# A change to a kernel

A Trainium2 kernel in raw Bass. Each change is traced through the code before it is run; then its result is given, and at the end why.

## The inputs

From the reference program:

~~~python
D_MODEL = 1024
BATCH = 1
SEQ = 256
DEPTH = 1
CTX_LEN = 256
GRID_W = 64
D_CONV = 1024
CONV_W = 3
N_Q_HEADS = 8
N_KV_HEADS = 2
HEAD_DIM = 128
GROUP = N_Q_HEADS // N_KV_HEADS
ROPE_THETA = 10000.0
D_FF = 2816
Q_BLOCK = 128
EPS = 1e-6
N_MOD = 9
Q_W = N_Q_HEADS * HEAD_DIM
KV_W = N_KV_HEADS * HEAD_DIM
PIECE_WIDTHS = (D_CONV, D_CONV, D_CONV, Q_W, KV_W, KV_W, 2 * D_MODEL)
D_IN = int(sum(PIECE_WIDTHS))
SPLITS = tuple(int(s) for s in np.cumsum(PIECE_WIDTHS)[:-1])
N_HEADS = 8
HEAD_DIM_2 = 64
N_KV = 2
GROUP_2 = N_HEADS // N_KV
ROT_DIM = HEAD_DIM_2 // 4
ROPE_THETA_2 = 500000.0
CMP_BLOCK = 32
CMP_STRIDE = 16
CMP_HIDDEN = 4 * HEAD_DIM_2
SEL_BLOCK = 64
SEL_TOPK = 16
WINDOW = 512
N_NSA_BRANCHES = 3
ATTN_WIDTH = N_HEADS * HEAD_DIM_2
KV_WIDTH = N_KV * HEAD_DIM_2
POOL_WIDTH = 512
POOL_WINDOWS = (2, 4, 8, 16)
POOL_GROUP = POOL_WIDTH // len(POOL_WINDOWS)
D_FF_2 = 4 * D_MODEL
IN_WIDTH = sum(IN_SIZES)
NEG_INF = -1e30
FORCE_SCORE = 1e4
def setup_inputs(seed=0):
    out = dict(first_inputs(seed))
    for name, value in second_inputs(seed + 1).items():
        if name != "x":
            out[name + "_2"] = value
    return out
def setup_inputs(seed=0):
    import zlib
    import numpy as np
    out = dict(_drawn_inputs(seed))
    spreads = {}
    factors = {'ctx': 5.715,
     'norm1_g': 3.085,
     'norm3_g': 3.623,
     'q_norm_g': 8.0,
     'k_norm_g': 8.0,
     'cmp_pe_k_2': 64.0,
     'cmp_pe_v_2': 8.0}
    for name, (base, spread) in spreads.items():
        noise = np.random.default_rng([zlib.crc32(name.encode()), seed]).standard_normal(out[name].shape)
        drawn = base * np.exp(spread * noise) if base else spread * noise
        out[name] = __import__('jax').numpy.asarray(drawn.astype(out[name].dtype))
    for name, factor in factors.items():
        out[name] = (out[name] * factor).astype(out[name].dtype)
    return out
~~~

## The kernel

This version passes the check below. Parts that the changes do not touch are left out, as marked.

~~~python
import itertools
from contextlib import ExitStack
import concourse.bass as bass
from concourse import mybir
F32 = mybir.dt.float32
F32R = mybir.dt.float32r
ACT = mybir.ActivationFunctionType
ALU = mybir.AluOpType
AX_X = mybir.AxisListType.X
ds = bass.ds
P = 128
D = 1024
KD = D // P
S = 256
CTX = 256
NB = S + CTX
TT = S // P
# ... lines 18 to 20 left out
SLABS = (8, 8, 6)
# ... lines 22 to 25 left out
C_K = C_Q + HQ * HD
C_V = C_K + HKV * HD
C_GATE = C_V + HKV * HD
N_MOD = 9
MOD_TILES = N_MOD * KD
MOD_ORDER = (1, 0, 2, 3, 4, 5, 6, 7, 8)
# ... lines 32 to 39 stand in the diff
C2_KS = C2_KC + 2 * G2 * DH
C2_KW = C2_KS + 2 * G2 * DH
C2_GATE = C2_KC + 6 * G2 * DH
C2_POOL = C2_GATE + 3 * H2
C2_MERGE = C2_POOL + 512
CB, CS = 32, 16
# ... lines 46 to 58 left out
V_C, V_N1, V_N2, V_N3, V_F1, V_MIX, V_MLP, V_F2 = 0, *(KD * i for i in range(2, 9))
# ... lines 60 to 81 left out
LANDED = 16
def program(nc, a, out):
    with ExitStack() as ctx:
        def sb(name, shape, dt=F32):
            return ctx.enter_context(nc.sbuf_tensor(name, shape, dt))
        def sem(name):
            return ctx.enter_context(nc.semaphore(name))
# ... lines 89 to 95 left out
        h_hi = sb("h_hi", [P, KD, NB], F32R)
        h_lo = sb("h_lo", [P, KD, NB], F32R)
        sq = sb("sq", [P, KD, NB])
        s1 = sb("s1", [P, 2, NB])
        t1 = sb("t1", [P, 2, NB])
        scr = sb("scr", [P, 4 * D])
        cst = sb("cst", [P, K_END])
        ones = sb("ones", [P, P])
        vec = sb("vec", [P, V_END])
# ... lines 105 to 110 stand in the diff
        gate_half = sb("gate_half", [P, 2, KD, 2])
        var = sb("var", [P, 2 * TT])
        root = sb("root", [P, 32])
        rstd = sb("rstd", [P, 32])
        q_scale = sb("q_scale", [P, HQ * TT])
        q_cur = sb("q_cur", [P, 2, S])
# ... lines 117 to 135 left out
        ps_u = ctx.enter_context(nc.psum_tensor("ps_u", [P, 4, 512], F32))
        ps_a = ctx.enter_context(nc.psum_tensor("ps_a", [P, 4, 512], F32))
        sq_flat = sq[:].rearrange("p k n -> p (k n)")
        bm = vec[:, V_BM:V_BM + MOD_TILES]
        pec = vec[:, V_PE:V_END]
        wg = late_w[:, L_WG:L_POOL].rearrange("p (k m) -> p k m", k=KD)
# ... lines 142 to 147 stand in the diff
        q_rows = x[:, :, S:NB]
        k_all = sq[:, 0:2, :]
        v_feat = sq[:, 2:4, :]
        v_tok = sq_flat[:, 4 * NB:6 * NB].rearrange("p (k g d) -> p k g d", k=4, g=HKV)
        y_conv = scr[:, 4 * NB:8 * NB].rearrange("p (m n) -> p m n", m=KD)
        g_conv = wide_scr[:, 0, :].rearrange("p (m n) -> p m n", m=KD)
# ... lines 154 to 162 left out
        cmp_v = s1[:, 0, 0:CS * G2 * NC].rearrange("p (l g c) -> p l g c", l=CS, g=G2)
        cmp_in = (cmp_k, cmp_v)
        g_feat = s1[0:3 * H2, 1, 0:S]
        hid_rows = q_cur[0:G2 * NC, :, :]
        cmp_w = (wide_scr[:], sq[:].rearrange("p (c k) n -> p c (k n)", c=2))
        q2 = x[:, 0:4, S:NB]
        r_ff = q_cur[:, 0, :]
        gates2 = sq[:].rearrange("p m (a n) -> p m a n", a=2)
# ... lines 171 to 179 left out
        def segs(n):
            return [(0, slice(0, S))] if n == S else [(0, slice(0, S)), (1, slice(S, NB))]
# ... lines 182 to 185 left out
        late = sem("late_landed")
        raw_landed = [sem("raw_landed0"), sem("raw_landed1")]
        mod_landed = [sem(f"mod_landed{i}") for i in range(4)]
        cmp_landed = [sem("cmp_k_w_landed"), sem("cmp_v_w_landed")]
        h_ready = sem("w_hi_ready")
        l_ready = sem("w_lo_ready")
# ... lines 192 to 197 stand in the diff
        pad_ready = sem("silu_pad_ready")
        sq_ready = sem("squares_ready")
        sq_sums = sem("squares_summed")
        var_steps = sem("var_steps")
        stat_done = sem("stat_done")
        root_done = sem("root_done")
# ... lines 204 to 213 left out
        gate_ready = sem("gate_ready")
        silu_done = sem("silu_done")
        prod_done = sem("prod_done")
        hh_done = sem("h_hi_done")
# ... lines 218 to 295 left out
        def _(sp):
            def load(pr, k, kcs):
                sp.wait_ge(l_ready, 4 * pr + (2 * k + 2))
                cols = slice(0, kcs * 2 * P)
                sp.dma_start(raw[:, k % 2, cols], a["stream"][2 * pr + k, :, cols]).then_inc(raw_landed[k % 2], LANDED)
            def units(first, count, kcs=KD):
                with sp.Fori(0, count // 2) as p:
                    for j in range(2):
                        load(p, first + j, kcs)
                if count % 2:
                    load(0, first + count - 1, kcs)
            def run(first, end):
                units(first, end - first)
            def mod_load(u, slot):
                sp.dma_start(mod_slots[slot], a["mods"][u]).then_inc(mod_landed[slot], LANDED)
            for u in range(4):
                mod_load(u, u)
            load(0, 0, KD)
            for u in range(4, MOD_FRONT):
# ... lines 315 to 335 stand in the diff
                    ins = sp.dma_start(cmp_w[i][:, c, :], a["cmp_w"][2 * i + c])
                    ins.then_inc(cmp_landed[i], 16)
            run(FIRST["ffn2"], FIRST["ffn2"] + 4)
            sp.wait_ge(drained, FIRST["wout"] + 2)
            cmp_weights(0)
            run(FIRST["ffn2"] + 4, FIRST["kcvc"] - 4)
            units(FIRST["kcvc"] - 4, 4, SLABS[2])
            run(FIRST["kcvc"], FIRST["kcvc"] + 4)
            sp.wait_ge(xl_ready, 4 * KD)
            cmp_weights(1)
            run(FIRST["kcvc"] + 4, UNITS)
            for i in range(4):
                chunks = slice(2 * i, 2 * i + 2)
                sp.wait_ge(x_normed, 2 * i + 2)
                sp.dma_start(out[:, chunks, :], x[:, chunks, 0:S]).then_inc(stored, 16)
            sp.wait_ge(stored, 16 * 4)
        @block.gpsimd
        def _(pool):
            def sums(n, width):
                for kc in range(1, SUMMED):
# ... lines 356 to 358 left out
                    pool.tensor_tensor(sq[:, 0, 0:width], sq[:, 0, 0:width], sq[:, kc, 0:width], ALU.add).then_inc(sq_sums, 1)
            sums(0, NB)
            sums(1, NB)
            for g in range(HKV):
                with pool.Fori(0, 2) as p:
                    for j in range(2):
                        k = FIRST["conv"] + 4 * g + j
                        if j == 0:
                            pool.wait_ge(drained, FIRST["gates"] + 2 + GROUP * (g + 1))
# ... lines 368 to 371 left out
            def pool_group(i):
                w = POOLS[i]
                first = 7 * i
# ... lines 375 to 378 left out
                pool.wait_ge(pool_steps, first + 1)
                width, step = 1, 0
                bufs = (s1[:, 0, :], s1[:, 1, :])
                while width < w:
                    dst, lo = bufs[step % 2], 2 * width - 1
                    prev = p_pad if step == 0 else bufs[(step - 1) % 2]
                    ins = pool.tensor_tensor(dst[:, lo:PAD + S], prev[:, lo:PAD + S], prev[:, lo - width:PAD + S - width], ALU.add)
                    step += 1
                    ins.then_inc(pool_steps, 1)
                    pool.wait_ge(pool_steps, first + 1 + step)
# ... lines 389 to 391 left out
                pool.tensor_tensor(res[:, 0:PAD], sums_w[:, PAD:2 * PAD], cnt, ALU.mult)
                pool.tensor_scalar(res[:, PAD:S], sums_w[:, 2 * PAD:PAD + S], 1.0 / w, None, ALU.mult)\
                    .then_inc(pool_steps, 6 - step)
                pool.wait_ge(pool_steps, first + 7)
                pool.tensor_tensor(pooled[:, i, :], res[:, 0:S], pooled[:, i, :], ALU.subtract).then_inc(pooled_ready, 1)
# ... lines 397 to 408 left out
        def _(act):
# ... lines 410 to 413 left out
            def split(pr, k, half):
                if half == 0:
                    act.wait_ge(raw_landed[k % 2], LANDED * pr + LANDED * (k // 2 + 1))
                act.wait_ge(halves_done, 4 * pr + (2 * k + half + 1))
                cols = slice(half * HALF, (half + 1) * HALF)
                act.activation(w_hi[:, k % 2, cols], raw[:, k % 2, cols], ACT.Copy).then_inc(h_ready, 1)
# ... lines 420 to 424 left out
            def bank(k, t, n=S):
                return ps_u[:, 2 * (k % 2) + t, 0:n]
            act.wait_ge(vec_landed, 16)
            act.wait_ge(pad_ready, 1)
            for i in range(2):
                act.activation(sc_pad[:, :, i], vec[:, V_C + i * KD:V_C + (i + 1) * KD], ACT.Silu).then_inc(pad_ready, 1)
            def token_squares(half):
                for kc in range(4 * half, 4 * half + 4):
                    act.wait_ge(x_landed[half], 16)
                    act.activation(sq[:, kc, :], x[:, kc, :], ACT.Square).then_inc(sq_ready, 1)
# ... lines 435 to 452 left out
            def squares(pr, k, m, n, gain=None):
                act.wait_ge(drained, 2 * pr + (k + 3))
                for t in range(2):
                    if gain is not None:
                        act.activation(sq[:, m + t, S:NB], x[:, m + t, 0:S], ACT.Square, scale=vcol(gain, m + t))
                    act.activation(sq[:, m + t, 0:n], x[:, m + t, 0:n], ACT.Square).then_inc(sq_ready, 1)
            def out_step(pr, k0, i, n, gain=None, last=True, more=True):
                if last and i == 1:
                    prepare_root()
                if last and i in (1, 2):
                    squares(pr, k0 + i - 1, 2 * i - 2, n, gain)
                if last and i == 3:
                    squares(pr, k0 + 2, 4, n, gain)
                    squares(pr, k0 + 3, 6, n, gain)
                elif more:
                    splits(pr, k0 + i + 2)
# ... lines 469 to 477 left out
            act.dma_start(late_w[:], a["late"]).then_inc(late, 16)
            splits(0, 1)
            def swiglu(base, count, n, gain):
                def slab(pr, k, c, chunks, last):
                    with act.Fori(0, chunks // 2) as p:
                        for j in range(2):
                            split(pr + p, k + j + 2, 0)
                            done(pr + p, k + j)
                            act.activation(s1[:, j, 0:n], bank(k + j, 0, n), ACT.Silu).then_inc(silu_done, 1)
                            act.wait_ge(prod_done, c + 2 * p + (j + 1))
                            act.activation(h_hi[:, 2 * p + j, 0:n], t1[:, j, 0:n], ACT.Copy).then_inc(hh_done, 1)
# ... lines 489 to 496 left out
            act.wait_ge(late, 16)
# ... lines 498 to 503 left out
            for t in range(HKV):
                act.activation(s1[:, t, :], bank(k, t, NB), ACT.Square).then_inc(k_squared, 1)
# ... lines 506 to 509 left out
            with act.Fori(0, 2) as p:
                for j in range(2):
# ... lines 512 to 514 left out
                    for t in range(2):
                        act.activation(q_sq[:, 4 * p + (2 * j + t), :], bank(k, t), ACT.Square).then_inc(q_squared, 1)
                    split(p, k + 2, 1)
            def gates(p):
                for j in range(2):
# ... lines 520 to 523 left out
                    act.activation(g_attn[:, 2 * p + j, :], bank(k, 1), ACT.Sigmoid).then_inc(gates_done, 1)
# ... lines 525 to 534 left out
            def head1_hi(h):
                act.wait_ge(pv_done, h + 1)
                act.activation(h_hi[:, h, S:NB], ps_a[:, 2, 0:S], ACT.Copy).then_inc(oh_ready, 1)
            def head1(pr, i, first=False):
# ... lines 539 to 547 left out
                act.activation(s1[:, i % 2, 0:S], bank(k, 0), ACT.Copy).then_inc(cg_copied, 1)
# ... lines 549 to 558 left out
            with act.Fori(0, 2) as p:
                for j in range(2):
                    k = FIRST["bg"] + j
                    split(p, k + 2, 0)
                    for t in range(2):
                        act.wait_ge(y_done, 4 * p + (2 * j + t + 1))
                        act.activation(h_hi[:, 4 * p + (2 * j + t), 0:S], t1[:, t, 0:S], ACT.Copy).then_inc(yh_done, 1)
                    split(p, k + 2, 1)
            head1_hi(HQ - 1)
            with act.Fori(0, 4) as p:
                for j in range(2):
# ... lines 570 to 572 left out
                    act.activation(x_hi[:, 2 * p + j, 0:S], t1[:, j, 0:S], ACT.Copy).then_inc(zh_done, 1)
# ... lines 574 to 643 left out
            with act.Fori(0, 2) as p:
# ... lines 645 to 650 left out
            for i in range(4):
# ... lines 652 to 654 left out
                act.activation(h_hi[:, i, S:NB], mixed[:, i, :], ACT.Copy).then_inc(ph_done, 1)
# ... lines 656 to 659 left out
            for u in range(4):
# ... lines 661 to 666 left out
                act.activation(x_hi[:, 2 * u:2 * u + 2, 0:S], t1[:, 0, :].rearrange("p (m n) -> p m n", m=2), ACT.Copy)\
                   .then_inc(zh_done, 1)
            for i in range(4):
# ... lines 670 to 673 left out
                act.wait_ge(drained, k + 3)
# ... lines 675 to 677 left out
                for t in range(2):
                    act.activation(sq[:, m + t, 0:S], x[:, m + t, 0:S], ACT.Square).then_inc(sq_ready, 1)
            roots(4, 2)
            def relu2(pr, k, c, last):
                with act.Fori(0, 2) as p:
                    for j in range(2):
                        split(pr + p, k + j + 2, 0)
                        for t in range(2):
                            act.wait_ge(relu_done, c - 44 + 4 * p + (2 * j + t + 1))
                            act.activation(t1[:, t, 0:S], s1[:, t, 0:S], ACT.Square).then_inc(prod_done, 1)
                        for t in range(2):
                            act.wait_ge(prod_done, c + 4 * p + (2 * j + t + 1))
                            act.activation(h_hi[:, 4 * p + (2 * j + t), 0:S], t1[:, t, 0:S], ACT.Copy).then_inc(hh_done, 1)
                        split(pr + p, k + j + 2, 1)
                for i in range(4):
                    out_step(pr, k + 4, i, S, None, last, not (last and i >= 2))
            with act.Fori(0, SLABS2 - 1) as s:
                relu2(s * 4, FIRST["ff"], s * 8 + 44, False)
            relu2(0, FIRST["ff"] + 8 * (SLABS2 - 1), 44 + 8 * (SLABS2 - 1), True)
            roots(5, 2)
        @block.vector
        def _(dve):
            dve.memset(ones[:], 1.0).then_inc(ones_ready, 1)
# ... lines 701 to 710 stand in the diff
                cols = slice(half * HALF, (half + 1) * HALF)
                dve.wait_ge(h_ready, 4 * pr + (2 * k + half + 1))
                dve.tensor_tensor(w_lo[:, k % 2, cols], raw[:, k % 2, cols], w_hi[:, k % 2, cols].bitcast(F32),
                                  ALU.subtract).then_inc(l_ready, 1)
            def splits(pr, k):
                split(pr, k, 0)
                split(pr, k, 1)
            def done(pr, k):
                dve.wait_ge(halves_done, 4 * pr + (2 * k + 6))
            def bank(k, t, n=S):
                return ps_u[:, 2 * (k % 2) + t, 0:n]
# ... lines 722 to 729 stand in the diff
                dve.tensor_tensor(mods[:, cols, :], turned_cols, bm[:, cols].unsqueeze(2).broadcast_to([P, KD, 2]), ALU.add)\
                   .then_inc(mods_ready, 1)
                dve.wait_ge(mods_ready, c + 1)
            def scale_of(i, chunk, v):
                dve.scalar_tensor_tensor(am[:, i, :, :], mods[:, chunk * KD:(chunk + 1) * KD, :], 1.0,
                                         vec[:, v:v + KD].unsqueeze(2).broadcast_to([P, KD, 2]), ALU.add, ALU.mult)\
                   .then_inc(scale_ready, 1)
            def gates_of(i, chunk):
                dve.tensor_scalar(gate_half[:, i, :, :], mods[:, chunk * KD:(chunk + 1) * KD, :], 0.5, None, ALU.mult)\
                   .then_inc(gate_ready, 1)
            def spread(n, tiles):
# ... lines 741 to 743 left out
                for t in range(tiles):
                    ins = dve.tensor_scalar(t1[:, 0, t * P:(t + 1) * P], ident, rstd[:, t:t + 1], None, ALU.mult)
                ins.then_inc(diag_done, 1)
            def norm_lo(n, i, width, scale, shift, at=0, held=None, between=None):
                dve.wait_ge(rb_done, n + 1)
                def z(kc):
                    for s, cols in segs(width):
                        spread_cols = slice(at + cols.start, at + cols.stop)
                        ins = dve.scalar_tensor_tensor(sq[:, kc, cols], x[:, kc, cols], scale(kc, s), ps_a[:, 2, spread_cols],
                                                       ALU.mult, ALU.mult)
                    ins.then_inc(z_ready, 1)
                def lo(kc):
                    dve.wait_ge(xh_ready, 8 * i + kc + 1)
                    for s, cols in segs(width):
                        hi = x_hi[:, kc, cols].bitcast(F32)
                        if shift is None:
                            ins = dve.tensor_tensor(x_lo[:, kc, cols], sq[:, kc, cols], hi, ALU.subtract)
                        else:
                            ins = dve.scalar_tensor_tensor(x_lo[:, kc, cols], sq[:, kc, cols],
                                                           mods[:, shift * KD + kc, s:s + 1], hi, ALU.add, ALU.subtract)
# ... lines 764 to 781 left out
            def add_out(pr, k, m, n, gate, b=None):
                done(pr, k)
                b = k if b is None else b
                for t in range(2):
                    for s, cols in segs(n):
                        if gate is None:
                            ins = dve.tensor_tensor(x[:, m + t, cols], bank(b, t, n)[:, cols], x[:, m + t, cols], ALU.add)
                        else:
                            ins = dve.scalar_tensor_tensor(x[:, m + t, cols], bank(b, t, n)[:, cols], gate(m + t, s),
                                                           x[:, m + t, cols], ALU.mult, ALU.add)
                ins.then_inc(drained, 1)
            def out_step(pr, k0, i, n, gate, last=True, more=True):
                hurry = last and more and i >= 2
                if more and not (hurry and i == 3):
                    split(pr, k0 + i + 2, 0)
                add_out(pr, k0 + i, 2 * i, n, gate)
                if hurry and i == 3:
                    split(pr, k0 + i + 1, 1)
                if more and not hurry:
                    split(pr, k0 + i + 2, 1)
            dve.wait_ge(vec_ready, 1)
            spread(0, 4)
            modulation(0, 1, 0)
            scale_of(0, 1, V_N1)
            dve.wait_ge(scale_ready, 1)
            splits(0, 0)
            def after_scales():
                modulation(1, 0, 1)
            norm_lo(0, 0, NB, modulated(0, 1), 0, between=after_scales)
            splits(0, 1)
# ... lines 812 to 848 stand in the diff
                        outs(s * 6, base + 8, False)
                    pairs(0, base + 24, count + 16, SLABS[2])
                    outs(0, base + 24 + SLABS[2], True)
            swiglu(FIRST["ffn1"], 0, NB, 0)
            dve.wait_ge(wg_done, 1)
            dve.tensor_tensor(wg_lo[:], wg, wg_hi[:].bitcast(F32), ALU.subtract).then_inc(wg_ready, 1)
# ... lines 855 to 857 left out
            modulation(7, 7, 0)
            scale_of(2, 7, V_N3)
            modulation(8, 8, 1)
            gates_of(1, 8)
            dve.wait_ge(scale_ready, 3)
            dve.wait_ge(gate_ready, 2)
            k = FIRST["k"]
            split(0, k + 2, 0)
            for t in range(HKV):
                dve.wait_ge(k_squared, t + 1)
                ins = dve.tensor_scalar(k_all[:, t, :], bank(k, t, NB), vcol(V_KG, 0), None, ALU.mult)
                ins.then_inc(drained if t else k_gained, 1)
# ... lines 870 to 872 left out
            dve.tensor_copy(v_feat[:, 0, :], bank(k + 1, 0, NB))
            dve.tensor_copy(v_feat[:, 1, :], bank(k + 1, 1, NB)).then_inc(drained, 1)
# ... lines 875 to 878 left out
            for t in range(8):
                ins = dve.tensor_scalar(t1[:, t // 4, (t % 4) * P:(t % 4 + 1) * P], ident, rstd[:, t:t + 1], None, ALU.mult)
            ins.then_inc(kdiag_done, 1)
            def q_gain(i):
                kq = FIRST["q"] + i
                split(0, kq + 2, 0)
                for t in range(2):
                    dve.wait_ge(q_squared, 2 * i + t + 1)
                    ins = dve.tensor_scalar(q_rows[:, 2 * i + t, :], bank(kq, t), vcol(V_QG, 0), None, ALU.mult)
                ins.then_inc(drained, 1)
# ... lines 889 to 893 left out
            for t in range(HKV):
                dve.wait_ge(krb_done, t + 1)
                dve.tensor_tensor(k_all[:, t, :], k_all[:, t, :], ps_a[:, 2 + t, :], ALU.mult).then_inc(k_normed, 1)
            q_gain(2)
            dve.wait_ge(k_normed, 2)
            for t in range(HKV):
# ... lines 900 to 902 left out
                dve.tensor_tensor(t1[:, 0, 0:S], k_all[:, t, 0:S], cos1, ALU.mult)
                dve.tensor_tensor(t1[:, 1, 0:S], ps_a[:, 2 + t, 0:S], sin1, ALU.mult).then_inc(k_terms, 1)
                dve.wait_ge(k_terms, t + 1)
                dve.tensor_tensor(k_all[:, t, 0:S], t1[:, 0, 0:S], t1[:, 1, 0:S], ALU.add).then_inc(k_ready, 1)
# ... lines 907 to 909 left out
            dve.wait_ge(drained, FIRST["gates"] + 2)
            with dve.Fori(0, 4) as p:
                for j in range(2):
# ... lines 913 to 917 left out
                    dve.tensor_tensor(t1[:, j, S:NB], ps_a[:, 2 + j, 0:S], sin1, ALU.mult).then_inc(q_terms, 1)
                    dve.wait_ge(q_terms, h + 1)
                    dve.wait_ge(gates_done, h + 1)
                    dve.tensor_tensor(q_rows[:, h, :], t1[:, j, 0:S], t1[:, j, S:NB], ALU.add).then_inc(drained, 1)
# ... lines 922 to 925 left out
            dve.tensor_scalar(q_scale[:], rstd[:, 16:32], float(HD) ** -0.5, None, ALU.mult).then_inc(q_scaled, 1)
# ... lines 927 to 934 left out
            def head1(pr, i, first=False):
# ... lines 936 to 941 left out
                for qt in range(TT):
                    dve.tensor_scalar(neg_top[:, qt:qt + 1], top[:, qt:qt + 1], q_scale[:, ds(2 * h + qt, 1)], -1.0,
                                      ALU.mult, ALU.mult).then_inc(nb_ready, 1)
# ... lines 945 to 949 left out
                for qt in range(TT):
                    dve.tensor_scalar(probs[:, qt, :], probs[:, qt, :], inv[:, qt:qt + 1], None, ALU.mult).then_inc(p_ready, 1)
                split(pr, k + 2, 0)
                dve.wait_ge(cg_copied, h + 1)
                dve.tensor_tensor(u_pad[:, 1:S + 1], s1[:, i % 2, 0:S], bank(k, 1), ALU.mult).then_inc(u_ready, 1)
                dve.wait_ge(u_ready, h + 1)
                dve.tensor_scalar(t1[:, 0, 0:S], u_pad[:, 0:S], vcol(V_CONV, h), None, ALU.mult).then_inc(conv_terms, 1)
                dve.wait_ge(conv_terms, 2 * h + 1)
                dve.scalar_tensor_tensor(t1[:, 1, 0:S], u_pad[:, 1:S + 1], vcol(V_CONV + KD, h), t1[:, 0, 0:S],
                                         ALU.mult, ALU.add).then_inc(conv_terms, 1)
                dve.wait_ge(conv_terms, 2 * h + 2)
                dve.scalar_tensor_tensor(y_conv[:, h, :], u_pad[:, 2:S + 2], vcol(V_CONV + 2 * KD, h), t1[:, 1, 0:S],
                                         ALU.mult, ALU.add).then_inc(drained, 1)
# ... lines 963 to 972 left out
            dve.wait_ge(drained, FIRST["bg"] + 2)
            with dve.Fori(0, 2) as p:
                for j in range(2):
# ... lines 976 to 978 left out
                    for t in range(2):
                        m = 4 * p + (2 * j + t)
                        dve.tensor_tensor(t1[:, t, 0:S], y_conv[:, m, :], bank(k, t), ALU.mult).then_inc(y_done, 1)
# ... lines 982 to 985 left out
                    ins.then_inc(drained, 1)
                    split(p, k + 2, 1)
            head1_lo(HQ - 1)
            with dve.Fori(0, 4) as p:
                for j in range(2):
# ... lines 991 to 994 left out
                    dve.tensor_tensor(t1[:, j, 0:S], g_conv[:, m, :], bank(k, 0), ALU.mult).then_inc(merge_terms, 1)
                    dve.tensor_tensor(t1[:, j, S:NB], g_attn[:, m, :], bank(k, 1), ALU.mult).then_inc(merge_terms, 1)
                    dve.wait_ge(merge_terms, 6 * p + (3 * j + 2))
                    dve.tensor_tensor(t1[:, j, 0:S], t1[:, j, 0:S], t1[:, j, S:NB], ALU.add).then_inc(merge_terms, 1)
                    dve.wait_ge(zh_done, m + 1)
                    dve.tensor_tensor(x_lo[:, m, 0:S], t1[:, j, 0:S], x_hi[:, m, 0:S].bitcast(F32), ALU.subtract)\
                       .then_inc(drained, 1)
# ... lines 1002 to 1008 left out
            dve.tensor_scalar(var[:], ps_a[:, 3, 0:2 * TT], 1.0 / D, None, ALU.mult).then_inc(var_steps, 1)
            dve.wait_ge(var_steps, 1)
            dve.tensor_scalar(var[:, 0:TT], var[:, 0:TT], EPS, None, ALU.add).then_inc(var_steps, 1)
# ... lines 1012 to 1019 left out
            for t in range(2):
                for g in range(G2):
                    for j in range(2):
                        rows = slice(j * DH, (j + 1) * DH)
# ... lines 1024 to 1027 left out
                ins.then_inc(cmp_ready if t == 0 else drained, 1)
# ... lines 1029 to 1032 left out
            for b in range(2):
# ... lines 1034 to 1036 left out
                dve.tensor_copy(v2_feat[:, b, :], bank(k + 1 + b, 1)).then_inc(drained, 1)
                split(0, k + 3 + b, 1)
            def rope2(n, rows, bank_cols, cos, sin, dst=None):
# ... lines 1040 to 1044 left out
                dve.tensor_tensor(t1[:, 1, 0:width], bank_cols, sin, ALU.mult).then_inc(rope2_terms, 1)
# ... lines 1046 to 1048 left out
            def queries(g):
                split(0, k + 5 + g, 0)
                dve.wait_ge(kv2_copied, g + 1)
                dve.drain().then_inc(drained, 1)
                split(0, k + 5 + g, 1)
            def pool_in(i):
# ... lines 1055 to 1058 left out
                dve.drain().then_inc(drained, 1)
# ... lines 1060 to 1084 left out
            def maxima(h, first):
# ... lines 1086 to 1090 left out
                dve.tensor_tensor(lo, lo, diag, ALU.add).then_inc(cmp_masked, 1)
                dve.tensor_tensor(hi[:, :, P:2 * P], hi[:, :, P:2 * P], diag, ALU.add).then_inc(cmp_masked, 1)
                dve.tensor_tensor(sc_c[:], ps_a[:, 1, 2 * P:2 * P + TT * 16].rearrange("p (t c) -> p t c", t=TT)[:, :, 0:NC],
                                  cadd, ALU.add).then_inc(cmp_masked, 1)
# ... lines 1095 to 1102 left out
            def scaled(h, r, g):
                dve.wait_ge(exp_done, 2 * HQ + h + 1)
                dve.tensor_tensor(sc_c[:], sc_c[:], cmul, ALU.mult).then_inc(cmp_steps, 1)
                dve.wait_ge(cmp_steps, 2 * h + 1)
                dve.tensor_reduce(total2[:, :, 0], sc_c[:], AX_X, ALU.add).then_inc(cmp_steps, 1)
# ... lines 1108 to 1112 left out
                dve.tensor_tensor(inv2[:], inv2[:], g_head[:, :, :, r + 4 * g], ALU.mult).then_inc(coef_steps, 1)
# ... lines 1114 to 1120 left out
            def head_lo(h, r, g):
                dve.wait_ge(oh_ready, HQ + h + 1)
                rows = slice(g * DH, (g + 1) * DH)
                dve.tensor_tensor(h_lo[rows, r, 0:S], ps_a[rows, 2, 0:S], h_hi[rows, r, 0:S].bitcast(F32), ALU.subtract)\
                   .then_inc(o2_done, 1)
            def head(h, r, g, before, first=False):
# ... lines 1127 to 1133 left out
                dve.tensor_copy(tick[:], eps).then_inc(drained, 1)
# ... lines 1135 to 1150 left out
            for u in range(4):
# ... lines 1152 to 1155 left out
                for t in range(2):
                    dve.tensor_tensor(t1[:, t, :].rearrange("p (m n) -> p m n", m=2), gates2[:, two, t, :],
                                      bank(k, t, NB).rearrange("p (m n) -> p m n", m=2), ALU.mult).then_inc(merge_terms, 1)
                dve.wait_ge(merge_terms, 24 + 3 * u + 2)
                dve.tensor_tensor(t1[:, 0, :], t1[:, 0, :], t1[:, 1, :], ALU.add).then_inc(merge_terms, 1)
                split(0, k + 2, 1)
                dve.wait_ge(zh_done, KD + u + 1)
                dve.tensor_tensor(x_lo[:, two, 0:S], t1[:, 0, :].rearrange("p (m n) -> p m n", m=2),
                                  x_hi[:, two, 0:S].bitcast(F32), ALU.subtract).then_inc(drained, 1)
            dve.wait_ge(x_scaled, 1)
            for i in range(4):
# ... lines 1167 to 1169 left out
                for t in range(2):
                    dve.wait_ge(xh_ready, 8 * 4 + m + t + 1)
                    dve.scalar_tensor_tensor(x_lo[:, m + t, S:NB], x[:, m + t, 0:S], vcol(V_MLP, m + t),
                                             x_hi[:, m + t, S:NB].bitcast(F32), ALU.mult, ALU.subtract).then_inc(xl_ready, 1)
# ... lines 1174 to 1178 left out
            def relu2(pr, k, c, last):
                with dve.Fori(0, 2) as p:
                    for j in range(2):
                        split(pr + p, k + j + 2, 0)
                        done(pr + p, k + j)
                        for t in range(2):
                            dve.scalar_tensor_tensor(s1[:, t, 0:S], bank(k + j, t), 0.0, r_ff, ALU.max, ALU.mult).then_inc(relu_done, 1)
                        for t in range(2):
                            m = 4 * p + (2 * j + t)
                            dve.wait_ge(hh_done, c + m + 1)
                            ins = dve.tensor_tensor(h_lo[:, m, 0:S], t1[:, t, 0:S], h_hi[:, m, 0:S].bitcast(F32), ALU.subtract)
                        ins.then_inc(drained, 1)
                        split(pr + p, k + j + 2, 1)
                for i in range(4):
                    out_step(pr, k + 4, i, S, None, last, not (last and i >= 2))
            with dve.Fori(0, SLABS2 - 1) as s:
# ... lines 1195 to 1198 left out
            for kc in range(KD):
                dve.scalar_tensor_tensor(x[:, kc, 0:S], x[:, kc, 0:S], vcol(V_F2, kc), ps_a[:, 2, 0:S], ALU.mult, ALU.mult)\
                   .then_inc(x_normed, 1)
        @block.tensor
        def _(pe):
            def turn(dst, src, n=P):
                return pe.transpose(dst, src, ident[0:n, 0:n])
            def stat(n, tiles):
                for kc in (*range(SUMMED, KD), 0):
# ... lines 1208 to 1211 left out
                    for t in range(tiles):
                        ins = pe.matmul(ps_a[:, 3, t:t + 1], sq[:, kc, t * P:(t + 1) * P], ones[:, 0:1],
                                        start=(kc == SUMMED and t == 0), stop=(kc == 0 and t == tiles - 1))
                ins.then_inc(stat_done, 1)
            def spread(n, tiles):
                pe.wait_ge(diag_done, n + 1)
                pe.matmul(ps_a[:, 2, 0:tiles * P], ones[:], t1[:, 0, 0:tiles * P], start=True, stop=True).then_inc(rb_done, 1)
            def mod(u, b, quarter, slot, landed, free):
                pe.wait_ge(mod_landed[slot], landed)
                if quarter == 0 and free:
                    pe.wait_ge(mod_turned, free)
                for kc in range(2):
                    for g in range(P // MOD_ROWS):
                        rows = slice(g * MOD_ROWS, (g + 1) * MOD_ROWS)
                        lo = (kc * (P // MOD_ROWS) + g) * MOD_COLS
# ... lines 1227 to 1236 stand in the diff
                span = kcs // parts
                for i in range(kcs):
                    if i in (0, 4):
                        pe.wait_ge(l_ready, 4 * pr + (2 * k + 5 + i // 4))
                    part, kc = divmod(i, span)
                    if ready is not None and part == 0:
# ... lines 1243 to 1255 left out
            def from_h(n):
                return lambda kc, t: (h_hi[:, kc, 0:n], h_lo[:, kc, 0:n])
            def both_h(kc, t):
                cols = slice(t * S, (t + 1) * S)
                return h_hi[:, kc, cols], h_lo[:, kc, cols]
            def normed(i):
                return lambda kc: pe.wait_ge(xl_ready, 8 * i + kc + 1)
            def drained_at(pr, k, per=1, step=1):
                return lambda kc: pe.wait_ge(drained, 2 * pr + (k + step * (kc // per) + 3))
            def swiglu(base, i, n):
                def slab(s, pr, k, chunks):
                    with pe.Fori(0, chunks // 2) as p:
                        for j in range(2):
                            unit(pr + p, k + j, from_x(n), n, ready=normed(i))
                    for o in range(4):
                        unit(pr, k + chunks + o, from_h(n), n, chunks, ready=drained_at(pr, k) if o == 0 else None)
                if n == NB:
                    for k, chunks in ((0, SLABS[0]), (12, SLABS[1]), (24, SLABS[2])):
                        for o in range(chunks + 4):
                            if o < chunks:
# ... lines 1276 to 1289 stand in the diff
                if u == 3:
                    stat(0, 4)
# ... lines 1292 to 1306 stand in the diff
            pe.wait_ge(k_squared, 2)
            pe.wait_ge(mod_turned, N_MOD)
            for t in range(HKV):
                for c in range(4):
                    at = 8 + 4 * t + c
                    ins = pe.matmul(ps_a[:, 1, at:at + 1], s1[:, t, c * P:(c + 1) * P], ones[:, 0:1], start=True, stop=True)
# ... lines 1313 to 1319 left out
            pe.wait_ge(drained, k + 4)
# ... lines 1321 to 1323 left out
            for t in range(HKV):
                pe.matmul(ps_a[:, 2 + t, :], ones[:], t1[:, t, :], start=True, stop=True).then_inc(krb_done, 1)
# ... lines 1326 to 1331 left out
            def q_stat(i):
                pe.wait_ge(q_squared, 2 * i + 2)
                for h in range(2 * i, 2 * i + 2):
                    for t in range(TT):
                        at = 16 + TT * h + t
                        ins = pe.matmul(ps_a[:, 1, at:at + 1], q_sq[:, h, t * P:(t + 1) * P], ones[:, 0:1], start=True, stop=True)
# ... lines 1338 to 1342 left out
            def gates(p, j):
                unit(p, FIRST["gates"] + j, from_x(S))
                if isinstance(p, int) and j == 0:
                    pe.wait_ge(drained, FIRST["gates"] + 2)
# ... lines 1347 to 1350 left out
            with pe.Fori(1, 4) as p:
# ... lines 1352 to 1355 left out
            def scores1(h, j, g, first=False):
                pe.wait_ge(qcur_ready, h + 1)
                if not first:
# ... lines 1359 to 1393 left out
            def branches_ready(kc):
                pe.wait_ge(drained, FIRST["bg"] + kc // 2 + 3)
# ... lines 1396 to 1416 left out
            def hidden(i):
# ... lines 1418 to 1420 left out
                else:
                    pe.wait_ge(drained, k + 3)
# ... lines 1423 to 1427 left out
            def swap_rows(rows, b):
                pe.matmul(ps_a[:, b, 0:rows.shape[-1]], swap2, rows, start=True, stop=True).then_inc(rope2_swapped, 1)
# ... lines 1430 to 1438 left out
            pe.wait_ge(drained, k + 5)
# ... lines 1440 to 1478 left out
            def scores(h, r, g, first=False):
                rows = slice(g * DH, (g + 1) * DH)
# ... lines 1481 to 1489 left out
                pe.matmul(ps_a[:, 0, :], q[1], kk2[rows, :], start=True, stop=True).then_inc(qk_done, 1)
# ... lines 1491 to 1505 left out
            def weighted(h, g):
                rows = slice(g * DH, (g + 1) * DH)
# ... lines 1508 to 1512 left out
                pe.matmul(ps_a[rows, 2, 0:S], vc_tok[:, g, :], q_cur[:, 1, :], start=False, stop=True).then_inc(pv_done, 1)
# ... lines 1514 to 1567 left out
def constants():
# ... lines 1569 to 1580 left out
    for ax, pos in enumerate((tok // 64, tok % 64)):
        ang = (pos.astype(f)[:, None] * inv).astype(f).T
        for half in range(2):
            rows = slice(ax * 2 * n + half * n, ax * 2 * n + (half + 1) * n)
# ... lines 1585 to 1609 left out
def lay_out(i):
    import numpy as np
    f = np.float32
    def rows(w, kc0=0, kcs=KD):
# ... lines 1614 to 1624 left out
    def pair(w0, col0, w1, col1):
        put(rows(w0)[:, :, col0:col0 + P], rows(w1)[:, :, col1:col1 + P])
    def swiglu(w_in, w_out):
        for s, chunks in enumerate(SLABS):
# ... lines 1629 to 1673 left out
    late = np.concatenate(
# ... lines 1675 to 1692 left out
~~~

## The check

Each version is built for the chip and then run in the instruction-level simulator with its race detector on. The run must end, and the outputs must be finite and agree with the reference within bounds. A version can fail by a data race, a semaphore race, a deadlock, NaN or inf, wrong values, a read of memory that it has not written, or a refusal by the build. The simulator fills memory that was never written with NaN and refuses most reads of bytes that still belong to an earlier tile.

## Change 1, to the kernel above

~~~diff
--- before.py
+++ after.py
@@ -32,8 +32,9 @@
 MOD_QUARTERS = 4
 MOD_FRONT = 2 * MOD_QUARTERS
 MOD_RIDE = N_MOD * MOD_QUARTERS - MOD_FRONT
-MOD_LATE = 7
+MOD_SUMMED = 5 * MOD_QUARTERS
 MOD_ROWS = 32
+MOD_BANKS = (0, 1, 2, 0, 1)
 MOD_COLS = KD * MOD_ROWS
 H2, G2, R2H, DH = 8, 2, 4, 64
 C2_KC = H2 * DH
@@ -105,6 +106,7 @@
         late_w = sb("late_w", [P, L_END])
         gg = sb("gg", [P, KD])
         sc_pad = sb("sc_pad", [P, KD, MOD_ROWS])
+        one_col = sb("one_col", [P, 2, MOD_ROWS])
         turned = sb("turned", [P, MOD_COLS])
         mods = sb("mods", [P, MOD_TILES, 2])
         am = sb("am", [P, 3, KD, 2])
@@ -142,6 +144,7 @@
         w_pool = late_w[:, L_POOL:L_W2].rearrange("p (i n) -> p i n", i=4)
         w2c = late_w[:, L_W2:L_END].rearrange("p (i h d) -> p i h d", i=2, h=2)
         mod_slots = (wide_scr[:, 0, :], wide_scr[:, 1, :], scr[:, 0:SLOT], scr[:, SLOT:2 * SLOT])
+        mod_sums = sq[:].rearrange("p (b v k) n -> p b v (k n)", b=2, v=2)
         probs = scr[:, 0:2 * NB].rearrange("p (t n) -> p t n", t=2)
         probs_t = scr[:, 2 * NB:4 * NB].rearrange("p (k n) -> p k n", k=4)
         q_sq = scr[:, 4 * NB:8 * NB].rearrange("p (h n) -> p h n", h=HQ)
@@ -192,6 +195,8 @@
         halves_done = sem("halves_done")
         drained = sem("unit_drained")
         mod_done = sem("mod_unit_done")
+        mod_added = sem("mod_products_added")
+        mod_summed = sem("mod_chunk_summed")
         mod_turned = sem("mod_turned")
         ones_ready = sem("ones_ready")
         vec_ready = sem("vec_ready")
@@ -315,21 +320,22 @@
                 sp.wait_ge(mod_done, u - 3)
                 mod_load(u, u - 4)
             load(0, 1, KD)
-            def riding_load(p, n):
-                sp.wait_ge(mod_done, 4 * p + (MOD_FRONT + n - 3))
-                mod_load(4 * p + (MOD_FRONT + n), n % 4)
-            with sp.Fori(0, MOD_RIDE // 4 - 1) as p:
-                for j in range(4):
-                    load(2 * p, 2 + j, KD)
-                    riding_load(p, j)
-            for n in range(MOD_RIDE - 4, MOD_RIDE):
+            def riding_load(n):
+                if n < 4:
+                    sp.wait_ge(mod_done, MOD_FRONT + n - 3)
+                elif n < MOD_SUMMED + 4:
+                    sp.wait_ge(mod_added, 4 * (n - 3))
+                else:
+                    sp.wait_ge(mod_done, MOD_FRONT + n - MOD_SUMMED - 3)
+                mod_load(MOD_FRONT + n, n % 4)
+            for n in range(MOD_RIDE):
                 load(0, 2 + n, KD)
-                if n == MOD_RIDE - 4:
-                    riding_load(0, n)
+                if n <= MOD_RIDE - 4:
+                    riding_load(n)
             units(2 + MOD_RIDE, 4, SLABS[2])
             units(FIRST["k"], 2)
             for n in range(MOD_RIDE - 3, MOD_RIDE):
-                riding_load(0, n)
+                riding_load(n)
             run(FIRST["k"] + 2, FIRST["ffn2"])
             def cmp_weights(i):
                 for c in range(2):
@@ -701,10 +707,13 @@
             dve.memset(u_pad[:], 0.0).then_inc(l_ready, 4)
             dve.memset(p_pad[:], 0.0).then_inc(drained, 2)
             dve.memset(sc_pad[:], 0.0).then_inc(pad_ready, 1)
+            dve.memset(one_col[:], 0.0).then_inc(ones_ready, 1)
             dve.memset(pc[:], 0.0).then_inc(ones_ready, 1)
             dve.memset(tick[:], 0.0).then_inc(o1_done, 1)
             dve.memset(vc_tok[:], 0.0).then_inc(ones_ready, 1)
-            dve.wait_ge(ones_ready, 3)
+            dve.wait_ge(ones_ready, 4)
+            for v in range(2):
+                dve.memset(one_col[:, v, v:v + 1], 1.0).then_inc(ones_ready, 1)
             def split(pr, k, half):
                 if half == 0:
                     dve.wait_ge(drained, 2 * pr + k)
@@ -722,8 +731,27 @@
             dve.wait_ge(vec_landed, 16)
             dve.tensor_tensor(gg[:], vec[:, V_F1:V_F1 + KD], vec[:, V_MIX:V_MIX + KD], ALU.mult).then_inc(vec_ready, 1)
             turned_cols = turned[:].rearrange("p (t c) -> p t c", c=MOD_ROWS)[:, :, 0:2]
+            def mod_products(n):
+                chunk, quarter = divmod(n, MOD_QUARTERS)
+                dve.wait_ge(mod_landed[n % 4], LANDED * (n // 4 + 3))
+                if quarter == 0 and chunk >= 2:
+                    dve.wait_ge(mod_summed, chunk - 1)
+                w = mod_slots[n % 4].rearrange("p (k c) -> p k c", k=2)
+                for kc in range(2):
+                    for v in range(2):
+                        total_v = mod_sums[:, chunk % 2, v, :]
+                        by = sc_pad[:, 2 * quarter + kc, v:v + 1]
+                        if quarter == 0 and kc == 0:
+                            ins = dve.tensor_scalar(total_v, w[:, kc, :], by, None, ALU.mult)
+                        else:
+                            dve.wait_ge(mod_added, 4 * n + 2 * kc + v - 1)
+                            ins = dve.scalar_tensor_tensor(total_v, w[:, kc, :], by, total_v, ALU.mult, ALU.add)
+                        ins.then_inc(mod_added, 1)
             def modulation(c, chunk, b):
-                dve.wait_ge(mod_done, MOD_QUARTERS * (c + 1))
+                if 2 <= c < 2 + MOD_SUMMED // MOD_QUARTERS:
+                    dve.wait_ge(mod_summed, c - 1)
+                else:
+                    dve.wait_ge(mod_done, MOD_QUARTERS * (c + 1) - (0 if c < 2 else MOD_SUMMED))
                 dve.transpose(turned[:], ps_a[:, b, 0:MOD_COLS]).then_inc(mod_turned, 1)
                 dve.wait_ge(mod_turned, c + 1)
                 cols = slice(chunk * KD, (chunk + 1) * KD)
@@ -812,37 +840,41 @@
             def swiglu(base, count, n, i):
                 def gate(m, s):
                     return gate_half[:, i, m, s:s + 1]
-                def pairs(pr, k, c, count, first=0):
+                def pair(pr, k, c, m, j):
+                    split(pr, k + 2, 0)
+                    dve.wait_ge(silu_done, c + 1)
+                    dve.tensor_tensor(t1[:, j, 0:n], s1[:, j, 0:n], bank(k, 1, n), ALU.mult).then_inc(prod_done, 1)
+                    dve.wait_ge(hh_done, c + 1)
+                    dve.tensor_tensor(h_lo[:, m, 0:n], t1[:, j, 0:n], h_hi[:, m, 0:n].bitcast(F32), ALU.subtract).then_inc(drained, 1)
+                    split(pr, k + 2, 1)
+                def pairs(pr, k, c, count):
                     with dve.Fori(0, count // 2) as p:
                         for j in range(2):
-                            split(pr + p, k + j + 2, 0)
-                            dve.wait_ge(silu_done, c + 2 * p + (j + 1))
-                            dve.tensor_tensor(t1[:, j, 0:n], s1[:, j, 0:n], bank(k + j, 1, n), ALU.mult)\
-                               .then_inc(prod_done, 1)
-                            dve.wait_ge(hh_done, c + 2 * p + (j + 1))
-                            dve.tensor_tensor(h_lo[:, 2 * p + (first + j), 0:n], t1[:, j, 0:n],
-                                              h_hi[:, 2 * p + (first + j), 0:n].bitcast(F32), ALU.subtract).then_inc(drained, 1)
-                            split(pr + p, k + j + 2, 1)
+                            pair(pr + p, k + j, c + 2 * p + j, 2 * p + j, j)
                 def outs(pr, k, last):
                     for o in range(4):
                         out_step(pr, k, o, n, gate, last)
                 if n == NB:
-                    pairs(0, base, count, 4)
-                    modulation(2, 2, 0)
-                    gates_of(0, 2)
-                    pairs(0, base + 4, count + 4, 4, 4)
-                    modulation(3, 3, 1)
-                    dve.wait_ge(gate_ready, 1)
-                    outs(0, base + 8, False)
-                    modulation(4, 4, 2)
-                    scale_of(1, 4, V_N2)
-                    pairs(0, base + 12, count + 8, 4)
-                    modulation(5, 5, 0)
-                    pairs(0, base + 16, count + 12, 4, 4)
-                    modulation(6, 6, 1)
-                    outs(0, base + 20, False)
-                    pairs(0, base + 24, count + 16, SLABS[2])
-                    outs(0, base + 30, True)
+                    at = 0
+                    for chunks in SLABS:
+                        for u in range(chunks + 4):
+                            if u < chunks:
+                                pair(0, base + at + u, count + u, u, u % 2)
+                            else:
+                                if u == chunks and at == 0:
+                                    dve.wait_ge(gate_ready, 1)
+                                out_step(0, base + at + chunks, u - chunks, n, gate, chunks == SLABS[2])
+                            if at + u < MOD_SUMMED:
+                                mod_products(at + u)
+                            c, late = divmod(at + u - 2, MOD_QUARTERS)
+                            if late == MOD_QUARTERS - 1 and 0 <= c < MOD_SUMMED // MOD_QUARTERS:
+                                modulation(2 + c, 2 + c, MOD_BANKS[c])
+                                if c == 0:
+                                    gates_of(0, 2)
+                                if c == 2:
+                                    scale_of(1, 4, V_N2)
+                        at += chunks + 4
+                        count += chunks
                 else:
                     with dve.Fori(0, 2) as s:
                         pairs(s * 6, base, s * 8 + count, SLABS[0])
@@ -1227,10 +1259,19 @@
                         ins = pe.matmul(ps_a[rows, b, 0:MOD_COLS], sc_pad[:, 2 * quarter + kc, :], mod_slots[slot][:, lo:lo + MOD_COLS],
                                         start=(quarter == 0 and kc == 0), stop=(quarter == MOD_QUARTERS - 1 and kc == 1))
                 ins.then_inc(mod_done, 1)
-            def riding(n):
+            def late(n):
                 u = MOD_FRONT + n
                 c = u // MOD_QUARTERS
-                mod(u, 1 if c == N_MOD - 1 else (c - 2) % 3 if c < N_MOD - 2 else 0, u % MOD_QUARTERS, n % 4, LANDED * (n // 4 + 3), c - 1)
+                mod(u, 1 if c == N_MOD - 1 else 0, u % MOD_QUARTERS, n % 4, LANDED * (n // 4 + 3), c - 1)
+            def mod_sum(c):
+                pe.wait_ge(mod_added, 4 * MOD_QUARTERS * (c + 1))
+                pe.wait_ge(mod_turned, c if c >= 3 else 2)
+                for v in range(2):
+                    for g in range(P // MOD_ROWS):
+                        rows = slice(g * MOD_ROWS, (g + 1) * MOD_ROWS)
+                        ins = pe.matmul(ps_a[rows, MOD_BANKS[c], 0:MOD_COLS], one_col[:, v, :],
+                                        mod_sums[:, c % 2, v, g * MOD_COLS:(g + 1) * MOD_COLS], start=(v == 0), stop=(v == 1))
+                ins.then_inc(mod_summed, 1)
             def unit(pr, k, operand, n=S, kcs=KD, ready=None, b=None, lag=2, parts=1):
                 pe.wait_ge(drained, 2 * pr + (k + 3 - lag))
                 b = k % 2 if b is None else b
@@ -1276,14 +1317,17 @@
                                 unit(0, base + k + o, from_x(n), n, ready=normed(i))
                             else:
                                 unit(0, base + k + o, from_h(n), n, chunks, ready=drained_at(0, base + k) if o == chunks else None)
-                            if k + o < MOD_RIDE - MOD_LATE:
-                                riding(k + o)
+                            c, behind = divmod(k + o - 1, MOD_QUARTERS)
+                            if behind == MOD_QUARTERS - 1 and c < MOD_SUMMED // MOD_QUARTERS:
+                                mod_sum(c)
+                            if k + o == MOD_SUMMED + 2:
+                                late(MOD_SUMMED)
                 else:
                     with pe.Fori(0, 2) as s:
                         slab(s, s * 6, base, SLABS[0])
                     slab(2, 0, base + 24, SLABS[2])
             pe.drain().then_inc(halves_done, 4)
-            pe.wait_ge(ones_ready, 1)
+            pe.wait_ge(ones_ready, 6)
             pe.wait_ge(pad_ready, 3)
             for u in range(MOD_FRONT):
                 mod(u, u // MOD_QUARTERS, u % MOD_QUARTERS, u % 4, LANDED * (u // 4 + 1), 0)
@@ -1292,15 +1336,15 @@
                 if u == 5:
                     spread(0, 4)
             swiglu(FIRST["ffn1"], 0, NB)
-            late_units = iter(range(MOD_RIDE - MOD_LATE, MOD_RIDE))
+            late_units = iter(range(MOD_SUMMED + 1, MOD_RIDE))
             for n in itertools.islice(late_units, 3):
-                riding(n)
+                late(n)
             stat(1, 4)
             for n in itertools.islice(late_units, 2):
-                riding(n)
+                late(n)
             spread(1, 4)
             for n in late_units:
-                riding(n)
+                late(n)
             k = FIRST["k"]
             unit(0, k, from_x(NB), NB, ready=normed(1))
             unit(0, k + 1, from_x(NB), NB)
~~~

### Trace

1. Hunks in order.
 - Constants: `MOD_SUMMED` = 20, `MOD_BANKS`; `MOD_LATE` goes.
 - `one_col` [P,2,32] is added, 256 B.
 - `mod_sums` is a view of `sq`.
 - Semaphores `mod_added` and `mod_summed` are added.
 - SP: `riding_load` is unrolled with three kinds of wait.
 - DVE: `one_col` memsets raise `ones_ready`; `mod_products` is added; `modulation` waits change; `swiglu` is unrolled through `pair`.
 - PE: `riding` becomes `late`, `mod_sum` is added, the in-slab schedule changes, the `ones_ready` wait becomes 6, and the late units start at 21.

2. Shapes. `sq` is 8 x 512, so each (b, v) of `mod_sums` holds 2 x 512 = 1024 columns. A slot splits as k=2, c=1024, matching the old `lo = (kc*4+g)*256`. Each total is the per-partition sum over 8 kc of weight times `sc_pad[:, 2*quarter+kc, v]`. The matmul with `one_col[:, v, :]` sums partitions into row v of each quadrant. `start=(v == 0)` comes once per quadrant, as its clearing requires. Rows 0 and 1 match `turned_cols`. The maths is the same, in fp32, and 256 columns fit a bank.

3. `one_col`: the zero memset is counted in `wait_ge(ones_ready, 4)` before the ones are written, and those two raise it to 6. PE waits for 6. The full SBUF total cannot be formed from the printed lines; growth is 256 B.

4. Same-engine read after write in `mod_products`: is the old `total_v` complete? Operation index is 4n+2kc+v; the previous one on the same v has index two lower, so its completion makes the count 4n+2kc+v-1, exactly the value waited for. For n=0, kc=1, v=0 that is 1; for n=1, kc=0, v=0 it is 3, index 2. Correct. The Trainium skill's VectorE page says the drain alone does not protect such a read; the semaphore does.

5. Slot reuse on SP. n=0: `mod_done` 5, front unit 4 released slot 0. n=4: `mod_added` 4, product 0. n=23: 80, product 19, the last. n=24: 8+24-20-3 = 9, late unit 20. n=27: 12, late unit 23. Landing counts: n=0 needs 48, the third load of slot 0; n=20 needs 16*8, the eighth. All agree.

6. `modulation` counts: c=0 and 1 wait for 4 and 8. c=7 waits for 32-20 = 12 = 8 front + 4 late; c=8 waits for 16. Agrees.

7. PE schedule: `divmod(k + o - 1, 4)` gives c=0 after unit 4, c=1 after 8, c=2 after 12, c=3 after 16, c=4 after 20. What does unit 0 give? `divmod(-1, 4)` is (-1, 3): behind is 3 and -1 < 5, and unlike the DVE test there is no `0 <= c`. So `mod_sum(-1)` is issued after unit 0.

8. What it does: waits for `mod_added` >= 0 and `mod_turned` >= 2, reads `mod_sums[:, 1]` = `sq[:, 4:8]`, writes `MOD_BANKS[-1]` = bank 1, and raises `mod_summed`. Is the read safe? Unit 0 has `ready=normed(i)`, so all eight `xl_ready` have arrived and the z values are written and finite. The next writer of that half is product 4, after `pair` 4, which depends on PE unit 4. Bank 1 was turned by `modulation(1)`, covered by the wait for 2. `mod_sum(1)` restarts bank 1 with `start`. The stray numbers are never turned.

9. `mod_summed` is now one ahead, so every wait passes one sum early. Is order lost? `modulation(2)` runs on DVE at index 5, after `pair` 5. That pair waits for `silu_done`, raised by ACT after `done` of unit 5. PE issues `mod_sum(0)` between units 4 and 5, and the TensorE page states that matmuls complete in program order. So bank 0 is complete. The others run at 9, 13, 17, 21, against sums after 8, 12, 16, 20; at 9 and 21 `add_out` waits through `done`. Each is covered.

10. Overwrite of totals: product 8 waits for `mod_summed` 1, met by the stray. It needs `mod_sum(0)` (after unit 4) finished; `add_out` of unit 8 gives this. Product 12 needs `mod_sum(1)`, after 8, and follows `pair` 12; product 16 needs `mod_sum(2)`, after 12. All covered. Only PE increments the semaphore, in one order, so no wait is met by unordered increments.

11. Forward waits: `mod_sum(c)` needs product 4c+3, which DVE runs after step 4c+3 without needing unit 4c+5. From n=4 on its loads wait for product n-4, before that for front unit n+4, each behind the load of unit 2+n. `late(20)` after unit 22 needs `mod_turned` 6, from `modulation(5)` at index 17. SP blocks at n=24 after loading unit 26, and needs only unit 22 and `late(20)`. No cycle appears.

12. Banks: `mod_sum(3)` waits for 3 turned and reuses bank 0; `mod_sum(4)` waits for 4 and reuses bank 1. `mod_sum(2)` takes bank 2 after `norm_lo` finished its z reads, proved by `xl_ready`. Late chunk 8 in bank 1 waits for 7 turned. No collision.

13. `sq` other users: product 0 overwrites z after `pair` 0, which follows all `xl_ready`; `lo` had waited for `xh_ready`, so ACT's reads are finished. At the end ACT's `squares` wait for `drained` of unit 30, raised after DVE's step 21 and after PE passed unit 20. Safe both ways.

14. `swiglu` unrolling: at = 0, 12, 24 and count = 0, 8, 16, as before; `u % 2` matches ACT's j; outs start at 8, 20, 30. `gates_of(0, 2)` runs at index 5, before the `gate_ready` wait at 8. The Fori path keeps its indices.

15. Name check: `def late(n)` hides semaphore `late` inside the PE block. No printed PE line uses that semaphore; the hidden ones are not shown. The DVE `late` is local to `swiglu`.

16. Weighing: the stray `mod_sum(-1)` is a real slip and the riskiest access, but its input is closed by `ready=normed(i)`, its bank by `mod_turned` 2, and the early count by PE order plus the wait for the following unit. The forecast is a pass, with leftover risk in that slip and in the hidden PE lines.

Verdict before the run: it passes the check (chance of passing: 80 in 100).

### Result

The version passed the check. It also gave the right result on a Trainium2 chip.

## Why change 1 passed

A near version deadlocked:

~~~text
DeadlockException: Deadlock detected!
simulate(): machine quiescent with 10 timeline(s) still parked — deadlock:
  Core 0: ACT waits for SP, SP waits for PE, PE waits for DVE, DVE waits for ACT.
  The program has branches, so an instruction said to be still to come may never run.
  Core 0: ACT is stuck at I-876 (RegisterAlu, just before kernel.py:425): raw_landed1 (Sem107) is 208 and must be >= 224. SP I-169 (DMACopy, kernel.py:305) would add 16, but comes 1 instruction after I-167, where SP is stuck; 9 more instructions would add to it.
[cut]
~~~

From that version to this one:

~~~diff
--- before.py
+++ after.py
@@ -1321,4 +1321,6 @@
                             if behind == MOD_QUARTERS - 1 and c < MOD_SUMMED // MOD_QUARTERS:
                                 mod_sum(c)
+                            if k + o == MOD_SUMMED + 2:
+                                late(MOD_SUMMED)
                 else:
                     with pe.Fori(0, 2) as s:
@@ -1335,6 +1337,6 @@
                     spread(0, 4)
             swiglu(FIRST["ffn1"], 0, NB)
-            late_units = iter(range(MOD_SUMMED, MOD_RIDE))
-            for n in itertools.islice(late_units, 4):
+            late_units = iter(range(MOD_SUMMED + 1, MOD_RIDE))
+            for n in itertools.islice(late_units, 3):
                 late(n)
             stat(1, 4)
~~~

The place most likely to break is the weight stream. After the load of unit 26, SP reaches `riding_load(24)`, whose wait is `mod_done` >= 8 + 24 - 20 - 3 = 9. PE has issued eight front units, so only `late(MOD_SUMMED)` can supply the ninth.

Here PE issues it under `if k + o == MOD_SUMMED + 2`, after unit 22, whose weights are already loaded. Its own needs can be met: load n=20 needs `mod_added` 68 (product 16), and `mod_turned` 6 comes from `modulation(5)` at index 17.

The near version lacks those two lines and issues unit 20 of the late ones only after `swiglu`, behind all 34 units. Unit 27 then needs weights that SP has not yet loaded. The message fits: `raw_landed1` is 208 = 13 * 16, the odd units 1 to 25, and 224 needs unit 27. SP waits for PE, PE for DVE, DVE for ACT and ACT for SP. The rule comes from the code: SP runs in program order, so a wait must not need work behind its own later loads.

The stray `mod_sum(-1)` after unit 0 is harmless: its input is finite, bank 1 has been turned, and `mod_sum(1)` restarts it. The sums' early count is covered by PE order and DVE's later waits.

The trace in hindsight. The forecast was right. Step 11 decided it, with the wait of 9 from step 5: SP "needs only unit 22 and `late(20)`", and PE issues both before unit 27. The recount agrees: 34 units, sums after 4, 8, 12, 16 and 20, turns at 5, 9, 13, 17 and 21, late waits of 12 and 16. The result settles the doubt over the stray `mod_sum(-1)` in steps 7 to 10: the passing version has it, and it did no harm in the simulator or on the chip. Step 15 rested on left-out PE lines for the name `late`, and said so; step 3 could not form the space total.

To carry over. When one in-order queue loads two interleaved streams, find for each buffer-reuse wait the exact instruction that raises it, and check that the consumer issues it before it needs any load queued behind that wait. When a loop index is shifted, run trip 0, since `divmod(-1, 4)` gives a remainder of 3.
